# A change to a kernel

A Trainium2 kernel in Tile for eight cores. Each change is traced through the code before it is run; then its result is given, and at the end why.

## The inputs

From the reference program:

~~~python
D_MODEL = 1024
BATCH = 1
SEQ = 1024
DEPTH = 1
D_MIX = D_MODEL
ATT_HEADS = 8
ATT_HEAD_DIM = 64
ATT_WIDTH = ATT_HEADS * ATT_HEAD_DIM
DILATED_GROUPS = ((128, 1), (512, 4), (2048, 16))
ATT_BLOCK = 128
MLSTM_HEADS = 4
MLSTM_HEAD_DIM = 128
MLSTM_WIDTH = MLSTM_HEADS * MLSTM_HEAD_DIM
MLSTM_CHUNK = 64
MLSTM_CONV = 4
D_FF = 2816
FFN_CONV = 3
EPS = 1e-6
PROJ_WIDTH = 3 * ATT_WIDTH + 4 * MLSTM_WIDTH + 2 * MLSTM_HEADS
SPLITS = (ATT_WIDTH, 2 * ATT_WIDTH, 3 * ATT_WIDTH,
          3 * ATT_WIDTH + MLSTM_WIDTH, 3 * ATT_WIDTH + 2 * MLSTM_WIDTH,
          3 * ATT_WIDTH + 3 * MLSTM_WIDTH, 3 * ATT_WIDTH + 4 * MLSTM_WIDTH,
          3 * ATT_WIDTH + 4 * MLSTM_WIDTH + MLSTM_HEADS)
kernel_name = "hymba_dilated_mlstm_convffn"
_first_inputs = setup_float32
_narrow_inputs = setup_float32
~~~

The reference program's inputs, by name, type and shape, before any split over the cores:

~~~text
x: bfloat16 [1, 1024, 1024]
w_in: bfloat16 [1, 1024, 3592]
mlstm_conv_w: bfloat16 [1, 4, 1024]
mlstm_conv_b: bfloat16 [1, 1024]
mlstm_i_bias: bfloat16 [1, 4]
mlstm_f_bias: bfloat16 [1, 4]
att_out_norm_w: bfloat16 [1, 512]
mlstm_out_norm_w: bfloat16 [1, 512]
w_out: bfloat16 [1, 1024, 1024]
mixer_norm_w: bfloat16 [1, 1024]
ffn_norm_w: bfloat16 [1, 1024]
w_ffn_up: bfloat16 [1, 1024, 5632]
ffn_conv_w: bfloat16 [1, 3, 5632]
ffn_conv_b: bfloat16 [1, 5632]
w_ffn_down: bfloat16 [1, 2816, 1024]
final_norm_w: bfloat16 [1024]
~~~

## The kernel

This version passes the check below.

~~~python
import math
from contextlib import ExitStack
import ml_dtypes
import numpy as np
import concourse.bass as bass
from concourse import mybir
ACTF = mybir.ActivationFunctionType
ALU = mybir.AluOpType
AX = mybir.AxisListType
BF = mybir.dt.bfloat16
F32 = mybir.dt.float32
GROUPS = [list(range(8))]
EPS = 1e-6
NEG = -1e30
def input_shard_spec():
    return {
        "mlstm_i_bias": (None, ("core_a", "core_b")),
        "mlstm_f_bias": (None, ("core_a", "core_b")),
    }
def _bf16_round(v):
    u = np.asarray(v, np.float32).view(np.uint32)
    r = ((u + 0x7FFF + ((u >> 16) & 1)) & 0xFFFF0000).astype(np.uint32)
    return r.view(np.float32)
def _bias_table():
    best = None
    for k in range(-400, 400):
        t = float(_bf16_round(np.float32(k / 256.0)))
        e = 0.0
        for m in (2.0, 3.0):
            e = max(e, abs(float(_bf16_round(np.float32(t + math.log(m)))) - (t + math.log(m))))
        if best is None or e < best[0]:
            best = (e, t)
    t = best[1]
    return [NEG, t, t + math.log(2.0), t + math.log(3.0)]
def _consts():
    tab = np.array(_bias_table(), np.float32)
    a = np.arange(128)
    q = np.zeros((128, 1024), np.float32)
    qt = np.zeros((128, 1024), np.float32)
    for c in range(8):
        d = (7 - c) * 128 + a[:, None] - a[None, :]
        cnt = ((d >= 0) & (d <= 128)).astype(int) + ((d >= 0) & (d <= 512) & (d % 4 == 0)) + ((d >= 0) & (d % 16 == 0))
        m = tab[cnt]
        q[:, c * 128:(c + 1) * 128] = m
        qt[:, c * 128:(c + 1) * 128] = m.T
    ident = np.eye(128, dtype=np.float32)
    sel = np.zeros((8, 8, 128), np.float32)
    for i in range(8):
        sel[i, i, :] = 1.0
    tri = np.triu(np.ones((8, 8), np.float32), 1)
    b = ml_dtypes.bfloat16
    tm = np.where(a[:, None] > a[None, :], 0.0, 3e38)
    cb = np.concatenate([ident, -ident, q, qt, tm], axis=1).astype(b)
    return cb, ident, sel.reshape(8, 1024), tri
def kernel(tc, ins, outs):
    nc = tc.nc
    out = outs[0][0]
    x = ins["x"][0]
    w_in = ins["w_in"][0]
    w_out = ins["w_out"][0]
    w_up = ins["w_ffn_up"][0]
    w_dn = ins["w_ffn_down"][0]
    V_, S_, T_, G_ = nc.vector, nc.scalar, nc.tensor, nc.gpsimd
    ccb, cid, csel, ctri = _consts()
    cb_d = nc.inline_tensor(ccb, name="c_cb")
    id_d = nc.inline_tensor(cid, name="c_id")
    sel_d = nc.inline_tensor(csel, name="c_sel")
    tri_d = nc.inline_tensor(ctri, name="c_tri")
    pid = nc.partition_id()
    hid = pid // 2
    with ExitStack() as es:
        cp = es.enter_context(tc.sbuf_pool(name="cp", bufs=1))
        wk = es.enter_context(tc.sbuf_pool(name="wk", bufs=3))
        pp = es.enter_context(tc.psum_pool(name="pp", bufs=2))
        def bank(name):
            return pp.tile([128, 512], F32, name=name, tag="a", bufs=5)
        def small(shape, dt, name):
            return pp.tile(shape, dt, name=name, tag="s", bufs=3)
        def ct(shape, dt, name, tag=None):
            return cp.tile(shape, dt, name=name, tag=tag or name)
        mhalf = ct([128, 8], F32, "mhalf")
        V_.memset(mhalf[:], -0.5)
        warm = ct([128, 1], F32, "warm")
        S_.activation(warm[:], mhalf[:, 0:1], ACTF.Exp)
        X = ct([128, 8, 1024], BF, "X")
        W = ct([128, 8, 578], BF, "W")
        cbt = ct([128, 2432], BF, "cbt")
        trim = cbt[:, 2304:2432]
        idb, nidb, bq, bqt = cbt[:, 0:128], cbt[:, 128:256], cbt[:, 256:1280], cbt[:, 1280:2304]
        vec = ct([64, 128], BF, "vec")
        vec2 = ct([8, 352], BF, "vec2")
        V_.memset(vec[:], 0.0)
        sy, ac = nc.sync, nc.scalar
        def load_x(i):
            sy.dma_start(X[:, i, :], x[i * 128:(i + 1) * 128, :])
        def load_w(eng, o, n, s):
            eng.dma_start(W[:, :, o:o + n], w_in[:, bass.ds(s, n)].rearrange("(k p) c -> p k c", p=128))
        load_x(0)
        ac.dma_start(vec[0:8, :], ins["mixer_norm_w"][0].rearrange("(k p) -> k p", p=128))
        sy.dma_start(cbt[:, 0:256], cb_d[:, 0:256])
        load_x(1)
        load_w(ac, 384, 64, 1024 + pid * 64)
        load_w(ac, 448, 64, 2560 + pid * 64)
        load_x(2)
        load_w(ac, 512, 64, 3072 + pid * 64)
        load_x(3)
        load_w(sy, 576, 1, 3584 + hid)
        load_w(sy, 577, 1, 3588 + hid)
        idf = ct([128, 128], F32, "idf")
        sy.dma_start(idf[:], id_d[:])
        load_w(sy, 0, 64, pid * 64)
        load_w(sy, 64, 64, 512 + pid * 64)
        load_w(sy, 128, 128, 1536 + hid * 128)
        load_w(sy, 256, 128, 2048 + hid * 128)
        ibias = ct([128, 2], BF, "ibias")
        sy.dma_start(ibias[:, 0:1], ins["mlstm_i_bias"][0:1, 0:1].to_broadcast([128, 1]))
        sy.dma_start(ibias[:, 1:2], ins["mlstm_f_bias"][0:1, 0:1].to_broadcast([128, 1]))
        tri = ct([8, 8], F32, "tri")
        sy.dma_start(tri[:], tri_d[:])
        cw = ins["mlstm_conv_w"][0].rearrange("j (e c) -> e j c", e=2)
        sy.dma_start(vec[24:28, :], cw[0, :, bass.ds(hid * 128, 128)])
        sy.dma_start(vec[28:32, :], cw[1, :, bass.ds(hid * 128, 128)])
        sy.dma_start(vec[32:34, :], ins["mlstm_conv_b"][0].rearrange("(e c) -> e c", e=2)[:, bass.ds(hid * 128, 128)])
        sel = ct([8, 1024], F32, "sel")
        sy.dma_start(sel[:], sel_d[:])
        load_x(4)
        load_x(5)
        sy.dma_start(cbt[:, 256:1280], cb_d[:, 256:1280])
        load_x(6)
        load_x(7)
        sy.dma_start(cbt[:, 1280:], cb_d[:, 1280:])
        sy.dma_start(vec[8:16, :], ins["ffn_norm_w"][0].rearrange("(k p) -> k p", p=128))
        sy.dma_start(vec[16:24, 0:64], ins["att_out_norm_w"][0].rearrange("(k p) -> k p", p=64))
        sy.dma_start(vec[16:24, 64:128], ins["mlstm_out_norm_w"][0].rearrange("(k p) -> k p", p=64))
        sy.dma_start(vec[40:48, :], ins["final_norm_w"][:].rearrange("(k p) -> k p", p=128))
        fw = ins["ffn_conv_w"][0]
        fb = ins["ffn_conv_b"]
        for gv in range(2):
            sy.dma_start(vec2[4 * gv:4 * gv + 3, :], fw[:, bass.ds(gv * 2816 + pid * 352, 352)])
            sy.dma_start(vec2[4 * gv + 3:4 * gv + 4, :], fb[:, bass.ds(gv * 2816 + pid * 352, 352)])
        xown = ct([128, 1024], BF, "xown")
        for g in range(8):
            sy.dma_start(xown[g * 16:(g + 1) * 16, :], x[bass.ds(g * 128 + pid * 16, 16), :])
        WO = ct([128, 8, 1024], BF, "WO")
        sy.dma_start(WO[0:64], w_out[0:512, :].rearrange("(r p) c -> p r c", p=64))
        sy.dma_start(WO[64:128], w_out[512:1024, :].rearrange("(r p) c -> p r c", p=64))
        WU = ct([128, 8, 704], BF, "WU")
        sy.dma_start(WU[:, :, 0:352], w_up[:, bass.ds(pid * 352, 352)].rearrange("(k p) c -> p k c", p=128))
        sy.dma_start(WU[:, :, 352:704], w_up[:, bass.ds(2816 + pid * 352, 352)].rearrange("(k p) c -> p k c", p=128))
        wdr = w_dn.rearrange("(r q) c -> r q c", q=352)
        CN = (128, 128, 96)
        onesf = ct([128, 128], F32, "onesf")
        V_.memset(onesf[:], 1.0)
        onesb = ct([128, 128], BF, "onesb")
        V_.memset(onesb[:], 1.0)
        xT = [ct([128, 8, 512], BF, f"xT{e}") for e in range(2)]
        VV = ct([128, 8, 2, 65], BF, "VV")
        V_.memset(VV[:, :, :, 64:65], 1.0)
        thO = ct([128, 8, 64], F32, "thO")
        Z = ct([128, 2, 8], F32, "Z")
        V_.memset(Z[:], 0.0)
        qT = ct([65, 1024], BF, "qT")
        kT = ct([65, 1024], BF, "kT")
        G_.memset(kT[64:65, :], 1.0)
        G_.memset(qT[64:65, :], 0.0)
        m65 = ct([128, 8, 65], BF, "m65")
        G_.memset(m65[:], 0.0)
        zero8 = ct([8, 128], F32, "zero8")
        V_.memset(zero8[:], 0.0)
        pm = ct([1, 9], F32, "pm")
        V_.memset(pm[:], 0.0)
        I32 = mybir.dt.int32
        def rsqrt(dst, v, shape):
            G_.tensor_tensor(dst, v, mhalf[0:shape[0], 0:shape[1]], ALU.pow)
        V0 = ct([128, 8], F32, "V0")
        vp = small([128, 8], BF, "vp0")
        T_.transpose(vp[:], vec[0:8, :], idb[0:8, 0:8])
        V_.tensor_copy(V0[:], vp[:])
        def fold(eng, lo, hi, ks=range(8)):
            for k in ks:
                eng.tensor_scalar(W[:, k, lo:hi], W[:, k, lo:hi], V0[:, k:k + 1], None, op0=ALU.mult)
        ssx = ct([128, 8], F32, "ssx")
        rsx = ct([128, 8], F32, "rsx")
        rsh = ct([128, 8], F32, "rsh")
        rsB = [ct([128, 512], F32, f"rsB{e}", tag="rsB") for e in range(2)]
        def x_turn(i):
            e, l = i // 4, i % 4
            tp = small([128, 8, 128], BF, "tp")
            for k in range(8):
                T_.transpose(tp[:, k, :], X[:, i, k * 128:(k + 1) * 128], idb)
            yield
            V_.tensor_copy(xT[e][:, :, l * 128:(l + 1) * 128], tp[:])
            yield
        def x_sq(i):
            sq = wk.tile([128, 1024], BF, name="sq", bufs=1)
            S_.activation(sq[:], X[:, i, :], ACTF.Square, accum_out=ssx[:, i:i + 1])
        def x_rs(i):
            c = slice(i, i + 2)
            V_.tensor_scalar(ssx[:, c], ssx[:, c], 1.0 / 1024, EPS, op0=ALU.mult, op1=ALU.add)
            rsqrt(rsx[:, c], ssx[:, c], (128, 2))
        def half_scale(c):
            V_.tensor_scalar(rsh[:, c], rsx[:, c], 0.5, None, op0=ALU.mult)
        def tok_scale(e):
            p = bank("rp")
            for l in range(4):
                dg = wk.tile([128, 128], F32, name="dg", bufs=4)
                V_.tensor_scalar(dg[:], idf[:], rsx[:, e * 4 + l:e * 4 + l + 1], None, op0=ALU.mult)
                T_.matmul(p[:, l * 128:(l + 1) * 128], onesf[:], dg[:], start=True, stop=True)
                if l % 2 == 1:
                    yield
            S_.copy(rsB[e][:], p[:])
            yield
        def tm_tile(i):
            e, l = i // 4, i % 4
            tm = small([128, 194], F32, "tm")
            for k in range(8):
                T_.matmul(tm[:], xT[e][:, k, l * 128:(l + 1) * 128], W[:, k, 384:578], start=(k == 0), stop=(k == 7))
            r = rsx[:, i:i + 1]
            V_.tensor_scalar(Z[:, :, i:i + 1], tm[:, 192:194].unsqueeze(2), r, None, op0=ALU.mult)
            V_.tensor_scalar(VV[:, i, :, 0:64], tm[:, 0:128].rearrange("p (u c) -> p u c", u=2), r, None, op0=ALU.mult)
            S_.activation(thO[:, i, :], tm[:, 128:192], ACTF.Tanh, scale=rsh[:, i:i + 1])
        def proj(p, e, lo, hi):
            for k in range(8):
                T_.matmul(p[:], W[:, k, lo:hi], xT[e][:, k, :], start=(k == 0), stop=(k == 7))
        def qk(e):
            p = bank("pq")
            proj(p, e, 0, 128)
            yield
            sl = slice(e * 512, (e + 1) * 512)
            V_.scalar_tensor_tensor(qT[0:64, sl], p[0:64, :], 0.125, rsB[e][0:64, :], op0=ALU.mult, op1=ALU.mult)
            V_.tensor_tensor(kT[0:64, sl], p[64:128, :], rsB[e][64:128, :], ALU.mult)
            yield
        DT = ct([128, 8, 1024], BF, "DT")
        em = ct([128, 8], F32, "em")
        def gates(e):
            gz = wk.tile([128, 2, 8], F32, name="gz", bufs=1)
            for u in range(2):
                V_.tensor_scalar(gz[:, u, :], Z[:, u, :], ibias[:, u:u + 1], None, op0=ALU.add)
            zf = gz[:, 1, :]
            ga = wk.tile([128, 8], F32, name="ga", bufs=1)
            V_.scalar_tensor_tensor(ga[:], zf, -1.0, zf, op0=ALU.mult, op1=ALU.min)
            S_.activation(ga[:], ga[:], ACTF.Exp)
            yield
            y0 = wk.tile([128, 8], F32, name="y0", bufs=1)
            V_.tensor_scalar(y0[:], ga[:], -0.251, 0.94, op0=ALU.mult, op1=ALU.add)
            V_.tensor_tensor(y0[:], y0[:], ga[:], ALU.mult)
            ey = wk.tile([128, 8], F32, name="ey", bufs=1)
            S_.activation(ey[:], y0[:], ACTF.Exp)
            yield
            nd = wk.tile([128, 2, 8], F32, name="nd", bufs=1)
            V_.scalar_tensor_tensor(nd[:, 0, :], ga[:], 1.0, ey[:], op0=ALU.add, op1=ALU.subtract)
            V_.scalar_tensor_tensor(nd[:, 1, :], ga[:], 1.0, ey[:], op0=ALU.add, op1=ALU.add)
            V_.reciprocal(nd[:, 1, :], nd[:, 1, :])
            V_.tensor_tensor(nd[:, 0, :], nd[:, 0, :], nd[:, 1, :], ALU.mult)
            V_.scalar_tensor_tensor(y0[:], nd[:, 0, :], 2.0, y0[:], op0=ALU.mult, op1=ALU.add)
            lf = wk.tile([128, 8], F32, name="lf", bufs=1)
            V_.scalar_tensor_tensor(lf[:], zf, 0.0, y0[:], op0=ALU.min, op1=ALU.subtract)
            yield
            g1 = small([8, 2, 128], F32, "g1")
            T_.transpose(g1[:, 0, :], lf[:], idf[:])
            T_.transpose(g1[:, 1, :], gz[:, 0, :], idf[:])
            gr = wk.tile([8, 2, 128], F32, name="gr", bufs=1)
            V_.tensor_copy(gr[:], g1[:])
            F = wk.tile([8, 128], F32, name="F", bufs=1)
            V_.tensor_tensor_scan(F[:], gr[:, 0, :], zero8[:], 0.0, ALU.add, ALU.add)
            yield
            g2 = small([8, 1], F32, "g2")
            T_.matmul(g2[:], tri[:], F[:, 127:128], start=True, stop=True)
            V_.tensor_scalar(F[:], F[:], g2[:], None, op0=ALU.add)
            A = wk.tile([8, 128], F32, name="A", bufs=1)
            V_.tensor_tensor(A[:], gr[:, 1, :], F[:], ALU.subtract)
            M = wk.tile([8, 128], F32, name="M", bufs=1)
            V_.tensor_tensor_scan(M[:], zero8[:], A[:], 0.0, ALU.add, ALU.max)
            yield
            g3 = small([1, 8], F32, "g3")
            T_.transpose(g3[:], M[:, 127:128], idf[0:8, 0:8])
            V_.tensor_tensor_scan(pm[:, 1:9], zero8[0:1, 0:8], g3[:], 0.0, ALU.add, ALU.max)
            yield
            g4 = small([8, 1], F32, "g4")
            T_.transpose(g4[:], pm[:, 0:8], idf[0:1, 0:1])
            V_.tensor_scalar(M[:], M[:], g4[:], None, op0=ALU.max)
            fm = wk.tile([8, 128], F32, name="fm", bufs=1)
            V_.tensor_tensor(fm[:], F[:], M[:], ALU.add)
            yield
            g5 = small([128, 2, 8], F32, "g5")
            T_.transpose(g5[:, 0, :], A[:], idf[0:8, 0:8])
            T_.transpose(g5[:, 1, :], fm[:], idf[0:8, 0:8])
            Ac = wk.tile([128, 8], F32, name="Ac", bufs=1)
            V_.tensor_scalar(Ac[:], g5[:, 0, :], math.log(0.25 * 128 ** -0.5), None, op0=ALU.add)
            S_.activation(em[:, e * 4:e * 4 + 4], g5[:, 1, e * 4:e * 4 + 4], ACTF.Exp, scale=-1.0)
            yield
            Mb = bank("Mb")
            for l in range(4):
                i = e * 4 + l
                T_.matmul(Mb[:, l * 128:(l + 1) * 128], sel[:, i * 128:(i + 1) * 128], M[:], start=True, stop=True)
            yield
            for j in range(e * 4 + 4):
                lo = max(j * 128, e * 512)
                S_.activation(DT[:, j, lo:(e + 1) * 512], Mb[:, lo - e * 512:], ACTF.Exp, bias=Ac[:, j:j + 1], scale=-1.0)
            yield
            for j in range(e * 4 + 4):
                if j >= e * 4:
                    d = DT[:, j, j * 128:(j + 1) * 128]
                    V_.tensor_tensor(d, d, trim, ALU.min)
            yield
        mqk = [ct([128, 1024], BF, f"mqk{u}") for u in range(2)]
        UH = ct([128, 2, 515], F32, "UH")
        V_.memset(UH[:, :, 0:3], 0.0)
        VC = ct([128, 10], F32, "VC")
        def conv_weights():
            vp = small([128, 64], BF, "vp1")
            T_.transpose(vp[:], vec[:], idb[0:64, 0:64])
            V_.tensor_copy(VC[:], vp[:, 24:34])
        def mixconv(e, u):
            p = bank("pc")
            proj(p, e, 128 + u * 128, 256 + u * 128)
            yield
            w = lambda j: VC[:, 4 * u + j:4 * u + j + 1]
            U = UH[:, u, :]
            if e == 1:
                V_.tensor_copy(U[:, 0:3], U[:, 512:515])
            V_.tensor_tensor(U[:, 3:515], p[:], rsB[e][:], ALU.mult)
            yield
            y = wk.tile([128, 512], F32, name="y")
            S_.activation(y[:], U[:, 3:515], ACTF.Identity, scale=w(3), bias=VC[:, 8 + u:9 + u])
            yield
            for s in range(1, 4):
                V_.scalar_tensor_tensor(y[:], U[:, 3 - s:515 - s], w(3 - s), y[:], op0=ALU.mult, op1=ALU.add)
            th = wk.tile([128, 512], F32, name="th", bufs=2)
            S_.activation(th[:], y[:], ACTF.Tanh, scale=0.5)
            V_.scalar_tensor_tensor(mqk[u][:, e * 512:(e + 1) * 512], th[:], 1.0, y[:], op0=ALU.add, op1=ALU.mult)
            yield
        O4 = [ct([128, 4, 2, 65], F32, f"O4{e}") for e in range(2)]
        Y = [ct([128, 4, 130], BF, f"Y{e}") for e in range(2)]
        def chunks(i):
            n = (i + 1) * 128
            return [(c, min(c + 512, n)) for c in range(0, n, 512)]
        def att_tile(i):
            e, l = i // 4, i % 4
            n = (i + 1) * 128
            qs = slice(i * 128, (i + 1) * 128)
            prev = -3.0e38
            for (c, d) in chunks(i):
                Sb = bank("S")
                T_.matmul(Sb[:, 0:d - c], qT[:, qs], kT[:, c:d], start=True, stop=True)
                jk = wk.tile([128, 512], BF, name="jk", bufs=1)
                if d == n:
                    acc = m65[:, i, 64:65]
                else:
                    m1 = wk.tile([128, 1], F32, name="m1")
                    acc = m1[:]
                V_.tensor_tensor_reduce(out=jk[:, 0:d - c], in0=Sb[:, 0:d - c], in1=bq[:, 1024 - n + c:1024 - n + d],
                                        scale=1.0, scalar=prev, op0=ALU.add, op1=ALU.max, accum_out=acc)
                prev = acc
            yield
            mp = small([65, 128], F32, "mp")
            T_.matmul(mp[:], m65[:, i, :], nidb, start=True, stop=True)
            S_.copy(qT[64:65, qs], mp[64:65, :])
            yield
            PT = wk.tile([128, 8, 128], BF, name="PT", bufs=3)
            for (c, d) in chunks(i):
                ST = bank("ST")
                T_.matmul(ST[:, 0:d - c], idb, bqt[:, 1024 - n + c:1024 - n + d], start=True, stop=False)
                for j in range(c // 128, d // 128):
                    T_.matmul(ST[:, j * 128 - c:(j + 1) * 128 - c], kT[:, j * 128:(j + 1) * 128], qT[:, qs], start=False, stop=(j == d // 128 - 1))
                S_.activation(PT[:, c // 128:d // 128, :], ST[:, 0:d - c].rearrange("p (j t) -> p j t", t=128), ACTF.Exp)
            yield
            PM = wk.tile([128, 8, 128], BF, name="PM", bufs=2)
            for (c, d) in chunks(i):
                SM = bank("SM")
                for j in range(c // 128, d // 128):
                    T_.matmul(SM[:, j * 128 - c:(j + 1) * 128 - c], mqk[1][:, j * 128:(j + 1) * 128], mqk[0][:, qs], start=True, stop=True)
                V_.tensor_tensor(PM[:, c // 128:d // 128, :], SM[:, 0:d - c].rearrange("p (j t) -> p j t", t=128), DT[:, c // 128:d // 128, qs], ALU.mult)
            yield
            oa = small([128, 2, 65], F32, "oa")
            for j in range(i + 1):
                T_.matmul(oa[:, 0, :], PT[:, j, :], VV[:, j, 0, :], start=(j == 0), stop=(j == i))
            for j in range(i + 1):
                T_.matmul(oa[:, 1, :], PM[:, j, :], VV[:, j, 1, :], start=(j == 0), stop=(j == i))
            V_.tensor_copy(O4[e][:, l], oa[:])
            yield
        def epilogue(e):
            o = O4[e]
            sq = wk.tile([128, 4, 2, 64], F32, name="osq", tag="tap", bufs=2)
            S_.activation(sq[:], o[:, :, :, 0:64], ACTF.Square)
            s2 = wk.tile([128, 4, 2], F32, name="s2", bufs=1)
            V_.tensor_reduce(s2[:], sq[:], axis=AX.X, op=ALU.add)
            d2 = wk.tile([128, 4, 2], F32, name="d2", bufs=1)
            V_.scalar_tensor_tensor(d2[:, :, 1], o[:, :, 1, 64], -1.0, em[:, e * 4:e * 4 + 4], op0=ALU.mult, op1=ALU.max)
            V_.tensor_tensor(d2[:, :, 1], o[:, :, 1, 64], d2[:, :, 1], ALU.max)
            V_.tensor_copy(d2[:, :, 0], o[:, :, 0, 64])
            V_.tensor_tensor(d2[:], d2[:], d2[:], ALU.mult)
            V_.scalar_tensor_tensor(d2[:], d2[:], 64 * EPS, s2[:], op0=ALU.mult, op1=ALU.add)
            ra = wk.tile([128, 4], F32, name="ra", bufs=1)
            V_.tensor_scalar(ra[:], d2[:, :, 0], 1.0 / 64, None, op0=ALU.mult)
            rsqrt(ra[:], ra[:], (128, 4))
            V_.scalar_tensor_tensor(Y[e][:, :, 64:128], thO[:, e * 4:e * 4 + 4, :], 1.0, o[:, :, 1, 0:64], op0=ALU.add, op1=ALU.mult)
            V_.tensor_scalar(Y[e][:, :, 128:130].bitcast(F32), d2[:, :, 1:2], 1.0 / 128, None, op0=ALU.mult)
            V_.tensor_tensor(Y[e][:, :, 0:64], o[:, :, 0, 0:64], ra[:].unsqueeze(2).to_broadcast([128, 4, 64]), ALU.mult)
        R1 = [ct([64, 8, 130], BF, f"R1{e}") for e in range(2)]
        def exchange1(e):
            with tc.collective(replica_groups=GROUPS, shared_outs=[R1[e][:]], sems=1) as cc:
                (rv,) = cc.sems
                inc = cc.remote_dma_broadcast_einops(R1[e][:].bitcast(I32), Y[e][:].bitcast(I32), remote_sem=rv,
                                                     rearrange="R (S p) i f -> S (i p) R f", sizes={"S": 8, "p": 16})
                cc.wait_inc(rv, inc, acquire=[R1[e][:]])
        VB = ct([128, 16], F32, "VB")
        FNc = ct([128, 8], F32, "FNc")
        VF = [ct([128, 8], F32, f"VF{c}") for c in range(3)]
        def late_columns():
            vp = small([128, 64], BF, "vp2")
            T_.transpose(vp[:], vec[:], idb[0:64, 0:64])
            V_.tensor_copy(VB[:], vp[:, 8:24])
            V_.tensor_scalar(VB[64:128, 8:16], VB[64:128, 8:16], 0.5, None, op0=ALU.mult)
            V_.tensor_copy(FNc[:], vp[:, 40:48])
            for c in range(3):
                n = CN[c]
                vp = small([128, 8], BF, "vp3")
                T_.transpose(vp[0:n, :], vec2[:, c * 128:c * 128 + n], idb[0:8, 0:8])
                V_.tensor_copy(VF[c][0:n, :], vp[0:n, :])
        hres = [ct([128, 8, 64], F32, f"h{e}", tag=f"O4{e}") for e in range(2)]
        hT = [ct([128, 8, 64], BF, f"hT{e}") for e in range(2)]
        HT = [ct([128, 8, 8, 64], BF, f"HT{e}", tag=f"xT{e}") for e in range(2)]
        def outproj(e):
            r1 = R1[e]
            sp = r1[:, :, 128:130].bitcast(F32).rearrange("p (h u) o -> p h (u o)", u=2)
            rs4 = wk.tile([64, 4], F32, name="rs4", bufs=1)
            V_.tensor_tensor(rs4[:].unsqueeze(2), sp[:, :, 0:1], sp[:, :, 1:2], ALU.add)
            rsqrt(rs4[:], rs4[:], (64, 4))
            V_.tensor_tensor(r1[:, :, 64:128].rearrange("p (h u) c -> p h u c", u=2), r1[:, :, 64:128].rearrange("p (h u) c -> p h u c", u=2),
                             rs4[:].unsqueeze(2).unsqueeze(3).to_broadcast([64, 4, 2, 64]), ALU.mult)
            yp = small([128, 8, 64], BF, "yp")
            for r in range(8):
                T_.transpose(yp[:, r, :], r1[:, r, 0:128], idb[0:64, 0:64])
            yT = wk.tile([128, 8, 64], BF, name="yT", bufs=1)
            V_.tensor_tensor(yT[:], yp[:], VB[:, 8:16].unsqueeze(2).to_broadcast([128, 8, 64]), ALU.mult)
            po = bank("po")
            for dt in range(8):
                ds_ = slice(dt * 128, (dt + 1) * 128)
                T_.matmul(po[:, dt * 64:(dt + 1) * 64], xown[:, ds_], idb[:, e * 64:(e + 1) * 64], start=(dt == 0), stop=False)
                for r in range(8):
                    T_.matmul(po[:, dt * 64:(dt + 1) * 64], WO[:, r, ds_], yT[:, r, :], start=False, stop=(r == 7 and dt == 7))
            po3 = po[:].rearrange("p (d t) -> p d t", t=64)
            sq = wk.tile([128, 8, 64], BF, name="hsq", bufs=1)
            S_.activation(sq[:], po3, ACTF.Square)
            st = small([64, 1], F32, "st")
            for dt in range(8):
                T_.matmul(st[:], sq[:, dt, :], onesb[:, 0:1], start=(dt == 0), stop=(dt == 7))
            hr = wk.tile([64, 1], F32, name="hr")
            V_.tensor_scalar(hr[:], st[:], 1.0 / 1024, EPS, op0=ALU.mult, op1=ALU.add)
            rsqrt(hr[:], hr[:], (64, 1))
            hw = wk.tile([128, 8, 64], F32, name="hw", tag="tap", bufs=2)
            V_.tensor_tensor(hw[:], po3, VB[:, 0:8].unsqueeze(2).to_broadcast([128, 8, 64]), ALU.mult)
            rd = wk.tile([64, 64], F32, name="rd", bufs=1)
            V_.tensor_scalar(rd[:], idf[0:64, 0:64], hr[:], None, op0=ALU.mult)
            rb = small([128, 64], F32, "rb")
            T_.matmul(rb[:], onesf[0:64, :], rd[:], start=True, stop=True)
            V_.tensor_tensor(hT[e][:], hw[:], rb[:].unsqueeze(1).to_broadcast([128, 8, 64]), ALU.mult)
            S_.copy(hres[e][:], po3)
        def exchange2(e):
            with tc.collective(replica_groups=GROUPS, shared_outs=[HT[e][:]], sems=1) as cc:
                (rv,) = cc.sems
                inc = cc.remote_dma_broadcast_einops(HT[e][:].rearrange("p r k t -> p r (k t)"), hT[e][:].rearrange("p k t -> p (k t)"),
                                                     remote_sem=rv, repeat="R p f -> S p R f")
                cc.wait_inc(rv, inc, acquire=[HT[e][:]])
        AR = ct([128, 9, 8, 64], BF, "AR", tag="W")
        RB = ct([128, 3, 8, 64], BF, "RB")
        AT = [[AR[:, 3 * e + c] for c in range(3)] for e in range(2)]
        RT = [[AR[:, 6 + c] for c in range(3)], [RB[:, c] for c in range(3)]]
        uc = ct([128, 6, 2], F32, "uc")
        def up(e, c):
            n = CN[c]
            ys = []
            for gv in range(2):
                pu = bank("pu")
                o = gv * 352 + c * 128
                for k in range(8):
                    T_.matmul(pu[0:n, :], WU[:, k, o:o + n], HT[e][:, :, k, :].rearrange("d r (i p) -> d i r p", p=16),
                              start=(k == 0), stop=(k == 7))
                w = lambda j: VF[c][0:n, 4 * gv + j:4 * gv + j + 1]
                u = uc[0:n, 2 * c + gv, :]
                y = wk.tile([128, 512], F32, name="y")
                S_.activation(y[0:n, :], pu[0:n, :], ACTF.Identity, scale=w(2), bias=w(3))
                yb = wk.tile([128, 512], BF, name="yb", bufs=4)
                for s in (1, 2):
                    d = y if s == 1 else yb
                    V_.scalar_tensor_tensor(d[0:n, s:], pu[0:n, 0:512 - s], w(2 - s), y[0:n, s:], op0=ALU.mult, op1=ALU.add)
                    if e == 1:
                        V_.scalar_tensor_tensor(d[0:n, 0:s], u[:, 2 - s:2], w(2 - s), y[0:n, 0:s], op0=ALU.mult, op1=ALU.add)
                if e == 0:
                    V_.tensor_copy(yb[0:n, 0:2], y[0:n, 0:2])
                    V_.tensor_copy(u, pu[0:n, 510:512])
                ys.append(yb)
            sg = wk.tile([128, 512], BF, name="sg", bufs=2)
            S_.activation(sg[0:n, :], ys[0][0:n, :], ACTF.Silu)
            nat = lambda t: t[0:n, :].rearrange("q (i s p) -> q i s p", i=4, s=8)
            V_.tensor_tensor(AT[e][c][0:n].rearrange("q s (i p) -> q i s p", p=16), nat(sg), nat(ys[1]), ALU.mult)
        def ffn_up(e):
            with tc.collective(replica_groups=GROUPS, shared_outs=[RT[e][c][0:CN[c]] for c in range(3)], sems=3, stream="up") as cc:
                for c in range(3):
                    up(e, c)
                    n = CN[c]
                    inc = cc.remote_dma_broadcast_einops(RT[e][c][0:n], AT[e][c][0:n], remote_sem=cc.sems[c], rearrange="R q S t -> S q R t")
                    cc.wait_inc(cc.sems[c], inc, acquire=[RT[e][c][0:n]])
        OA = [ct([64, 8, 1024], BF, f"OA{e}", tag=("DT", "WO")[e]) for e in range(2)]
        WD = [ct([128, 8, 1024], BF, f"WD{c}", tag=("WD0", "WD1", "X")[c]) for c in range(3)]
        def load_wd():
            for c in range(3):
                n = CN[c]
                nc.sync.dma_start(WD[c][0:n], wdr[:, c * 128:c * 128 + n, :].rearrange("r p c -> p r c"))
        def down(e):
            pd = bank("pd")
            for c in range(3):
                n = CN[c]
                for r in range(8):
                    for dt in range(8):
                        T_.matmul(pd[:, dt * 64:(dt + 1) * 64], WD[c][0:n, r, dt * 128:(dt + 1) * 128], RT[e][c][0:n, r, :],
                                  start=(c == 0 and r == 0 and dt == 0), stop=(c == 2 and r == 7 and dt == 7))
            f = wk.tile([128, 8, 64], F32, name="f", tag="tap", bufs=2)
            V_.tensor_tensor(f[:], pd[:].rearrange("p (d t) -> p d t", t=64), hres[e][:], ALU.add)
            sq = wk.tile([128, 8, 64], BF, name="hsq", bufs=1)
            S_.activation(sq[:], f[:], ACTF.Square)
            fs = small([64, 1], F32, "fs")
            for dt in range(8):
                T_.matmul(fs[:], sq[:, dt, :], onesb[:, 0:1], start=(dt == 0), stop=(dt == 7))
            fb_ = wk.tile([128, 8, 64], BF, name="fb", tag="yT", bufs=1)
            V_.tensor_tensor(fb_[:], f[:], FNc[:].unsqueeze(2).to_broadcast([128, 8, 64]), ALU.mult)
            ft = small([64, 8, 128], BF, "ft")
            for dt in range(8):
                T_.transpose(ft[:, dt, :], fb_[:, dt, :], idb)
            fv = wk.tile([64, 1], F32, name="fv", bufs=1)
            V_.tensor_scalar(fv[:], fs[:], 1.0 / 1024, EPS, op0=ALU.mult, op1=ALU.add)
            fr = wk.tile([64, 1], F32, name="fr", bufs=1)
            rsqrt(fr[:], fv[:], (64, 1))
            O = wk.tile([64, 8, 128], BF, name="O", tag="PM", bufs=2)
            S_.activation(O[:, 0:4], ft[:, 0:4], ACTF.Identity, scale=fr[:])
            V_.tensor_scalar(O[:, 4:8], ft[:, 4:8], fr[:], None, op0=ALU.mult)
            with tc.collective(replica_groups=GROUPS, shared_outs=[OA[e][:]], sems=1, stream="out") as cc:
                (rv,) = cc.sems
                inc = cc.remote_dma_broadcast_einops(OA[e][:], O[:].rearrange("p d t -> p (d t)"), remote_sem=rv, repeat="R p f -> S p R f")
                cc.wait_inc(rv, inc, acquire=[OA[e][:]])
            ov = out.rearrange("(e i r p) c -> e i p r c", e=2, i=4, r=8)
            for i in range(4):
                (nc.sync if i % 2 == 0 else nc.scalar).dma_start(ov[e, i], OA[e][i * 16:(i + 1) * 16])
        hp = tc.high_priority
        def attend(tiles):
            gens = {i: att_tile(i) for i in tiles}
            a = tiles[0]
            for i, st in ((0, 1), (1, 1), (0, 2), (2, 1), (1, 2), (0, 1), (3, 1), (2, 2), (1, 1), (0, 1), (3, 2), (2, 1), (1, 1), (3, 1), (2, 1), (3, 1)):
                for _ in range(st):
                    next(gens[a + i])
        EN = mybir.EngineType
        def run(g):
            for _ in g:
                pass
        with tc.manual_schedule(engines={EN.PE, EN.DVE, EN.Activation}):
            for i in range(2):
                run(x_turn(i))
                x_sq(i)
            x_sq(2)
            run(x_turn(2))
            x_rs(0)
            x_sq(3)
            run(x_turn(3))
            x_rs(2)
            half_scale(slice(0, 4))
            fold(V_, 384, 578)
            tm_tile(0)
            fold(V_, 0, 128, range(4))
            tm_tile(1)
            fold(V_, 0, 128, range(4, 8))
            tm_tile(2)
            fold(V_, 128, 384, range(5))
            tm_tile(3)
            g, q, ts = gates(0), qk(0), tok_scale(0)
            m0, m1 = mixconv(0, 0), mixconv(0, 1)
            x4, x5, x6, x7 = [x_turn(i) for i in range(4, 8)]
            next(g)
            next(ts)
            next(g)
            next(ts)
            x_sq(4)
            next(x4)
            next(x5)
            next(g)
            fold(V_, 128, 384, range(5, 8))
            run(ts)
            next(q)
            next(g)
            next(x4)
            x_sq(5)
            next(m0)
            next(q)
            next(x5)
            next(g)
            x_sq(6)
            next(m1)
            next(x6)
            conv_weights()
            next(g)
            next(m0)
            next(g)
            next(m1)
            next(x6)
            next(x7)
            next(m0)
            next(g)
            next(g)
            next(g)
            next(m0)
            next(m1)
            x_rs(4)
            next(x7)
            next(g)
            next(m1)
            x_sq(7)
            x_rs(6)
            half_scale(slice(4, 8))
        for i in range(4, 8):
            tm_tile(i)
        run(tok_scale(1))
        load_wd()
        attend(range(0, 4))
        epilogue(0)
        exchange1(0)
        with hp():
            run(gates(1))
        late_columns()
        run(qk(1))
        run(mixconv(1, 0))
        run(mixconv(1, 1))
        with hp():
            outproj(0)
        exchange2(0)
        attend(range(4, 8))
        epilogue(1)
        exchange1(1)
        ffn_up(0)
        with hp():
            outproj(1)
        exchange2(1)
        down(0)
        ffn_up(1)
        down(1)
~~~

## The check

Each version is built for the chip and then run in the instruction-level simulator with its race detector on. The run must end, and the outputs must be finite and agree with the reference within bounds. A version can fail by a data race, a semaphore race, a deadlock, NaN or inf, wrong values, a read of memory that it has not written, or a refusal by the build. The simulator fills memory that was never written with NaN and refuses most reads of bytes that still belong to an earlier tile. Tile gives a tile its slot at its first write; tiles of one tag take their slots in the order in which the code first writes them, while other ready work may be reordered; a deadlock over slots is found when the kernel is built.

## Change 1, to the kernel above

~~~diff
--- before.py
+++ after.py
@@ -189,7 +189,10 @@
             for k in range(8):
                 T_.transpose(tp[:, k, :], X[:, i, k * 128:(k + 1) * 128], idb)
             yield
-            V_.tensor_copy(xT[e][:, :, l * 128:(l + 1) * 128], tp[:])
+            if i < 6:
+                V_.tensor_copy(xT[e][:, :, l * 128:(l + 1) * 128], tp[:])
+            else:
+                S_.copy(xT[e][:, :, l * 128:(l + 1) * 128], tp[:])
             yield
         def x_sq(i):
             sq = wk.tile([128, 1024], BF, name="sq", bufs=1)
@@ -304,30 +307,34 @@
                     V_.tensor_tensor(d, d, trim, ALU.min)
             yield
         mqk = [ct([128, 1024], BF, f"mqk{u}") for u in range(2)]
-        UH = ct([128, 2, 515], F32, "UH")
+        UH = ct([128, 2, 516], BF, "UH")
+        CD = ct([128, 8, 128], BF, "CD")
         V_.memset(UH[:, :, 0:3], 0.0)
         VC = ct([128, 10], F32, "VC")
         def conv_weights():
             vp = small([128, 64], BF, "vp1")
             T_.transpose(vp[:], vec[:], idb[0:64, 0:64])
             V_.tensor_copy(VC[:], vp[:, 24:34])
+            for j in range(8):
+                G_.tensor_scalar(CD[:, j, :], idb, VC[:, j:j + 1], None, op0=ALU.mult)
         def mixconv(e, u):
             p = bank("pc")
             proj(p, e, 128 + u * 128, 256 + u * 128)
             yield
-            w = lambda j: VC[:, 4 * u + j:4 * u + j + 1]
             U = UH[:, u, :]
             if e == 1:
                 V_.tensor_copy(U[:, 0:3], U[:, 512:515])
             V_.tensor_tensor(U[:, 3:515], p[:], rsB[e][:], ALU.mult)
             yield
+            pv = bank("pv")
+            for j in range(4):
+                T_.matmul(pv[:], CD[:, 4 * u + j, :], U[:, j:j + 512], start=(j == 0), stop=(j == 3))
+            b = VC[:, 8 + u:9 + u]
             y = wk.tile([128, 512], F32, name="y")
-            S_.activation(y[:], U[:, 3:515], ACTF.Identity, scale=w(3), bias=VC[:, 8 + u:9 + u])
-            yield
-            for s in range(1, 4):
-                V_.scalar_tensor_tensor(y[:], U[:, 3 - s:515 - s], w(3 - s), y[:], op0=ALU.mult, op1=ALU.add)
+            S_.activation(y[:], pv[:], ACTF.Identity, bias=b)
             th = wk.tile([128, 512], F32, name="th", bufs=2)
             S_.activation(th[:], y[:], ACTF.Tanh, scale=0.5)
+            yield
             V_.scalar_tensor_tensor(mqk[u][:, e * 512:(e + 1) * 512], th[:], 1.0, y[:], op0=ALU.add, op1=ALU.mult)
             yield
         O4 = [ct([128, 4, 2, 65], F32, f"O4{e}") for e in range(2)]
@@ -357,7 +364,7 @@
             T_.matmul(mp[:], m65[:, i, :], nidb, start=True, stop=True)
             S_.copy(qT[64:65, qs], mp[64:65, :])
             yield
-            PT = wk.tile([128, 8, 128], BF, name="PT", bufs=3)
+            PT = wk.tile([128, 8, 128], BF, name="PT", bufs=4)
             for (c, d) in chunks(i):
                 ST = bank("ST")
                 T_.matmul(ST[:, 0:d - c], idb, bqt[:, 1024 - n + c:1024 - n + d], start=True, stop=False)
@@ -575,6 +582,7 @@
             g, q, ts = gates(0), qk(0), tok_scale(0)
             m0, m1 = mixconv(0, 0), mixconv(0, 1)
             x4, x5, x6, x7 = [x_turn(i) for i in range(4, 8)]
+            conv_weights()
             next(g)
             next(ts)
             next(g)
@@ -589,46 +597,68 @@
             next(g)
             next(x4)
             x_sq(5)
+            next(x6)
             next(m0)
             next(q)
             next(x5)
             next(g)
             x_sq(6)
+            next(x7)
             next(m1)
             next(x6)
-            conv_weights()
+            x_sq(7)
             next(g)
             next(m0)
-            next(g)
+            next(x7)
+            next(g)
+            x_rs(4)
             next(m1)
-            next(x6)
-            next(x7)
+            x_rs(6)
+            tm_tile(4)
+            next(g)
+            tm_tile(5)
+            next(g)
             next(m0)
-            next(g)
-            next(g)
+            half_scale(slice(4, 8))
+            tm_tile(6)
+            next(m1)
             next(g)
             next(m0)
             next(m1)
-            x_rs(4)
-            next(x7)
-            next(g)
-            next(m1)
-            x_sq(7)
-            x_rs(6)
-            half_scale(slice(4, 8))
-        for i in range(4, 8):
-            tm_tile(i)
-        run(tok_scale(1))
-        load_wd()
-        attend(range(0, 4))
-        epilogue(0)
-        exchange1(0)
-        with hp():
-            run(gates(1))
+            tm_tile(7)
+            next(g)
+        at = {i: att_tile(i) for i in range(8)}
+        g, q, ts = gates(1), qk(1), tok_scale(1)
+        m0, m1 = mixconv(1, 0), mixconv(1, 1)
+        def steps(*gs):
+            for v in gs:
+                next(v, None)
+        def urgent(v):
+            with hp():
+                next(v, None)
+        with tc.manual_schedule(engines={EN.PE}):
+            steps(at[0], at[1], at[2], at[3])
+            for _ in range(3):
+                urgent(g)
+            steps(at[0], at[1], at[0], at[1])
+            load_wd()
+            run(ts)
+            urgent(g)
+            steps(at[2], at[3], at[2], q)
+            urgent(g)
+            steps(at[0], at[1], at[0], at[3])
+            urgent(g)
+            steps(q, m0, at[2], at[1])
+            urgent(g)
+            steps(at[3], at[2], m0, m1, at[3])
+            epilogue(0)
+            exchange1(0)
+            urgent(g)
+            steps(m1)
+            urgent(g)
+            steps(m0, m0, m1, m1)
+            urgent(g)
         late_columns()
-        run(qk(1))
-        run(mixconv(1, 0))
-        run(mixconv(1, 1))
         with hp():
             outproj(0)
         exchange2(0)
~~~

### Trace

1. The diff, hunk by hunk.
- `x_turn`: for i = 6, 7 the copy out of `tp` (tag "s") to `xT[1]` goes to ScalarE.
- `UH` becomes bf16 [128, 2, 516]; `CD` [128, 8, 128] bf16 is new and is filled in `conv_weights` by GpSimd; `mixconv` takes four matmuls into a new bank `pv` (tag "a", 5 slots) and has four yields where it had five.
- `PT` goes from 3 to 4 buffers.
- First schedule block: `conv_weights()`, `x6`, `x7`, `x_sq(7)`, `x_rs(4)`, `x_rs(6)` and `tm_tile(4..7)` move; `half_scale(slice(4, 8))` lands between `tm_tile(5)` and `tm_tile(6)`.
- Second block: attention tiles 0 to 3, `gates(1)`, `qk(1)`, `tok_scale(1)` and `mixconv(1, u)` are interleaved by hand, with only PE fixed in order.

2. ScalarE copy. `tp` is 8 × 128 × 2 = 2048 bytes, one bank, read by ScalarE and written to SBUF bf16. The PSUM page of the Trainium skill allows ScalarE reads of any dtype. Legal.

3. Convolution algebra. The old code gave `U[:, 3:515]` times w(3) and, for s = 1, 2, 3, `U[:, 3 - s:515 - s]` times w(3 - s). With j = 3 - s that is `U[:, j:j + 512]` times w(j). The new code uses `CD[:, 4 * u + j, :]`, a diagonal of `VC[:, 4u + j]`, against the same slice for j = 0..3. The last slice ends at 515, so element 515 of 516 is never read. For e = 1 the halo 0:3 comes from 512:515; for e = 0 the memset supplies it. The group has start at j = 0 and stop at j = 3, over 512 fp32 columns, one bank. The bias moves to the Identity activation. The extra bf16 rounding is of the order already used elsewhere.

4. Moved `conv_weights`. It reads `vec[:]`, memset and then loaded by DMAs traced earlier; `VC` is written before the GpSimd loop reads it. GpSimd operands are all SBUF (`CD`, `idb`, `VC`). No missing writer there.

5. PSUM slots, first block. Tag "s": `tp4`, `tp5` open, then g1 makes three; `tp4` closes; `tp6` opens; `tp5` closes; g2 and `tp7` each fit; `tp6` and `tp7` close before `tm_tile(4)`. Peak three. Tag "a": `pq`, `pc` and later `Mb` with `pv` stay at or under three. Could a PE instruction wait for a slot freed behind it? Not in this order.

6. PSUM slots, second block. For i < 4 each `chunks(i)` has one chunk, so `Sb`, `ST`, `SM` are read in the step that writes them. `pq`, two `pc`, `Mb`, `pv` peak under five. `PT` opens for tiles 0, 1, 2, then 3 after tile 0's fifth step; `PM` of tile 2 comes after tile 0's `oa`. No cycle appears.

7. Space. The change is -2056 (`UH`), +2048 (`CD`), +2048 (`PT`) bytes. Adding the tags per partition: `X` 16384, `W` 9248, `cbt` 4864, `WO` 16384, `WU` 11264, `xT` 16384, `VV` 2080, `thO` 2048, `qT`/`kT` 4096, `m65` 1040, `zero8` 512, `sel` 4096, `idf` 512, `vec`/`vec2` 960, `xown` 2048, ones 768, `DT` 16384, `rsB` 2048, `mqk` 4096, `O4` 4160, `Y` 2080, `R1` 4160, `hT` 2048, `RB` 3072, `WD0`/`WD1` 32768, `CD` 2048, `UH` 2064: 167616. The large `wk` tags add 39936, the 8-row gate tiles and `rd` 3328, and the small columns about 1.4 KiB padded. That is near 212300, against about 208 KiB. Tight but inside.

8. Moved `tm_tile`. Each call ends with `S_.activation(thO[:, i, :], tm[:, 128:192], ACTF.Tanh, scale=rsh[:, i:i + 1])`. Who writes `rsh[:, 4:8]`? Only `half_scale`, as `V_.tensor_scalar(rsh[:, c], rsx[:, c], 0.5, ...)`. The first call covers 0:4. In the new text the order is `x_rs(4)`, `next(m1)`, `x_rs(6)`, `tm_tile(4)`, `next(g)`, `tm_tile(5)`, `next(g)`, `next(m0)`, `half_scale(slice(4, 8))`, `tm_tile(6)`. `rsx[:, 4:6]` is written in time, so `Z` and `VV` are good. `rsh[:, 4:5]` and `rsh[:, 5:6]` are not: no line writes them before the Tanh of tiles 4 and 5.

9. Could scheduling still put the write first? Dependencies are tracked in traced order, so the later `half_scale` is a write after those reads and waits for them. ScalarE and VectorE are also both in the fixed set of this block. `rsh` is a live tile with only its first 16 bytes per partition written; bytes 16 to 23 are fresh memory of a one-buffer tag with no earlier tile, and no memset covers `rsh`. The two activations therefore read never-written bytes, NaN in the simulator, on every schedule.

10. Step counts in the second block. `gates` has eleven yields: ga, ey, lf, F, M, pm, fm, em, Mb, the DT exponentials, the `trim` minimum. In the first block `next(g)` occurs eleven times. In the second, `urgent(g)` occurs 3 + 1 + 1 + 1 + 1 + 1 + 1 + 1 = 10 times. The tenth runs the exponentials; nothing resumes the generator for `V_.tensor_tensor(d, d, trim, ALU.min)`. The diagonal blocks j = 4..7 of `DT` stay unmasked, so later tokens enter the mLSTM sums: a second fault, of wrong values, met later.

11. Other counts: `qk` 2 of 2, `m0` and `m1` 4 of 4 each, each attention tile 5 of 5, `ts` run out. `rsB[1]` shares one slot with `rsB[0]`, whose last readers are traced in the first block; it closes.

12. Ranking. The read of `rsh[:, 4:6]` is certain and precedes the whole second block. The missing `trim` step would give wrong values afterwards. The forecast is a failure by a read of memory never written; a report under the NaN heading is the nearest alternative.

Verdict before the run: it reads memory that it has not written, or goes out of bounds (chance of passing: 2 in 100).

### Result

The version read memory that it had not written, or went out of bounds.

~~~text
concourse.bass_interp.WorkerFailure: Worker process crashed during simulation: 1 (exit code 1), 2 (exit code 1), 3 (exit code 1), 4 (exit code 1), 5 (exit code 1), 6 (exit code 1), 7 (exit code 1), 8 (exit code 1)
Worker 1 raised RuntimeError: Attempt to read data for sbuf tensor rsh_203 (id: 35) accessed memory that's uninitialized
(The other workers' errors are in this exception's `raised`, and on stderr.)
~~~

## Trying a fix

Steps 8 and 9 hold: the uninitialized `rsh_203` is `rsh`, whose columns 4 and 5 the moved `tm_tile(4)` and `tm_tile(5)` read before `half_scale(slice(4, 8))`. That call belongs after `x_rs(6)`. Step 10 also holds, so `gates(1)` needs an eleventh `urgent(g)`.

~~~diff
--- before.py
+++ after.py
@@ -615,4 +615,5 @@
             next(m1)
             x_rs(6)
+            half_scale(slice(4, 8))
             tm_tile(4)
             next(g)
@@ -620,5 +621,4 @@
             next(g)
             next(m0)
-            half_scale(slice(4, 8))
             tm_tile(6)
             next(m1)
@@ -659,4 +659,5 @@
             steps(m0, m0, m1, m1)
             urgent(g)
+            urgent(g)
         late_columns()
         with hp():
~~~

Both `x_rs` calls precede the moved `half_scale`, so all of `rsh[:, 4:8]` is written before any Tanh takes it as scale, and no VectorE instruction waits on one behind it. The eleventh resume masks the diagonal blocks of `DT` before tiles 4 to 7 are traced. Neither edit adds a tile. The remaining risk is the bf16 rounding in `UH`, or an ordering fault in the second block, which has not yet run. Chance of passing: 87 in 100.

The patched version passed the check.

The patched version passed, in the simulator and not on a chip. Both orders in it, the early write of `rsh[:, 4:8]` and the resumed `trim` step, ran together, so the need for the eleventh `urgent(g)` is shown by the code and by no run of its own. The patch cures the fault: the reads now depend on the write. It gives up no part of the change.

## Why change 1 failed

Tile takes dependencies in traced order, so outside a run-time loop a write traced after a read does not supply it. The run agrees with this rule: the simulator refused the read of `rsh`, and accepted it once the write was traced first. In the kernel before the change, `half_scale(slice(4, 8))` closed the first block and the loop of `tm_tile` calls followed it.

The second fault has its own rule: a generator executes its last stage only if it is resumed that far. `run(gates(1))` had exhausted it before the change.

A chip's result would suffer from the first fault too: the code makes the scale whatever those SBUF bytes hold, which spoils `thO[:, 4:6]` (not run).

The trace in hindsight. The forecast was right, and by the real cause. Steps 8 and 9 decided it.

Step 1 is false in "four yields where it had five": the old `mixconv` has four yields and the new one also has four. Step 3 is false in "The bias moves to the Identity activation": the old Identity activation already took `bias=VC[:, 8 + u:9 + u]`, and what leaves it is `scale=w(3)`. Neither slip bears on the fault.

Step 10 recounts correctly. The patched version adds the resume that was missing; the effect of that fault alone was not run.

Step 7's space doubt is settled, because the build let the simulation start; its column total was an estimate.

To carry over. When per-tile calls are moved forward in a hand-ordered schedule, check for each column slice they read that the call writing that slice is still traced earlier. For a generator resumed by hand, also count the resumes against its yields.
